# A change to a kernel

A Trainium2 kernel in raw Bass. Each change is traced through the code before it is run; then its result is given, and at the end why.

## The inputs

From the reference program:

~~~python
D_MODEL = 2048
BATCH = 1
SEQ = 256
DEPTH = 1
MIX_WIDTH = D_MODEL
ATTN_WIDTH = MIX_WIDTH // 2
SSM_WIDTH = MIX_WIDTH - ATTN_WIDTH
ATTN_HEAD_DIM = 128
ATTN_HEADS = ATTN_WIDTH // ATTN_HEAD_DIM
MOBA_BLOCK = 256
MOBA_TOPK = 3
Q_CHUNK = 32
SSM_HEAD_DIM = 64
SSM_HEADS = SSM_WIDTH // SSM_HEAD_DIM
SSM_GROUPS = 2
SSM_HEADS_PER_GROUP = SSM_HEADS // SSM_GROUPS
SSM_STATE = 128
SSM_CONV = 4
SSD_CHUNK = 128
XBC_WIDTH = SSM_WIDTH + 2 * SSM_GROUPS * SSM_STATE
IN_COLS = 3 * ATTN_WIDTH + SSM_WIDTH + XBC_WIDTH + SSM_HEADS
SPLIT_POINTS = (ATTN_WIDTH, 2 * ATTN_WIDTH, 3 * ATTN_WIDTH,
                3 * ATTN_WIDTH + SSM_WIDTH, 3 * ATTN_WIDTH + SSM_WIDTH + XBC_WIDTH)
D_FF = 5632
FFN_CONV = 3
EPS = 1e-6
ATTN_WIDTH_2 = D_MODEL // 2
HEAD_DIM_ATTN = 128
N_HEADS_ATTN = ATTN_WIDTH_2 // HEAD_DIM_ATTN
DILATION_PATTERNS = ((128, 1), (512, 4), (2048, 16))
RET_WIDTH = D_MODEL // 2
N_HEADS_RET = 4
RET_V_DIM = RET_WIDTH // N_HEADS_RET
RET_CHUNK = 128
def setup_inputs(seed=0):
    out = dict(first_inputs(seed))
    for name, value in second_inputs(seed + 1).items():
        if name != "x":
            out[name + "_2"] = value
    return out
def setup_inputs(seed=0):
    import zlib
    import numpy as np
    out = dict(_drawn_inputs(seed))
    spreads = {}
    factors = {'norm1_w': 2.876,
     'q_norm_w': 8.0,
     'k_norm_w': 8.0,
     'ssm_conv_b': 3.1,
     'ssm_norm_w': 4.646,
     'norm2_w': 4.511,
     'ffn_conv_b': 4.483,
     'norm_gain_2': 8.0,
     'b_ada_2': 4.977,
     'ret_decay_logit_f_2': 21.984,
     'final_gain_2': 23.03,
     'ret_decay_logit_b_2': 26.032}
    for name, (base, spread) in spreads.items():
        noise = np.random.default_rng([zlib.crc32(name.encode()), seed]).standard_normal(out[name].shape)
        drawn = base * np.exp(spread * noise) if base else spread * noise
        out[name] = __import__('jax').numpy.asarray(drawn.astype(out[name].dtype))
    for name, factor in factors.items():
        out[name] = (out[name] * factor).astype(out[name].dtype)
    return out
~~~

## The kernel

This version passes the check below. Parts that the changes do not touch are left out, as marked.

~~~python
from contextlib import ExitStack
import concourse.bass as bass
from concourse import mybir
F32 = mybir.dt.float32
F32R = mybir.dt.float32r
ALU = mybir.AluOpType
ACT = mybir.ActivationFunctionType
AX_X = mybir.AxisListType.X
P = 128
S = 256
D = 2048
DT = D // P
EPS = 1e-6
SCALE = float(P) ** -0.5
HEADS = 8
SSM_HEADS = 16
FF_TILES = 44
FF_GROUPS = FF_TILES // 4
RET_HEADS = 4
RAW = 8
SPLIT = 4
LEAD = 4
B_IN, B_OUT, B_FF = 0, 11, 15
B_IN2 = B_FF + 3 * FF_GROUPS
B_OUT2 = B_IN2 + 14
BLOCKS = B_OUT2 + 4
G_IN, G_OUT, G_FF = 0, 11, 15
# ... lines 28 to 34 stand in the diff
NAT, NAT2 = (9, 10), (6, 7, 10, 13)
CONVERTED = (80, 81, 82, 83, 87, 91)
OUT_TILES = [8, 9, 10, 11, 12, 13, 14, 15, 0, 1, 2, 3, 4, 5, 6, 7]
OUT_UNITS = ([(0, k) for k in range(5)] + [(1, k) for k in range(5)] + [(0, 5), (1, 5)] + [(0, 6), (0, 7), (1, 6), (1, 7)]
# ... lines 39 to 45 left out
COLS = dict(norm1=16, norm2=16, ssm_norm=8, q_norm=1, k_norm=1, gain2=16, final=16, b_ada=48,
            d_skip=8, ssm_conv=12 * 5, ffn_conv=88 * 4, dt_bias=1, a_log=1, decay=8, eps=1)
# ... lines 48 to 51 left out
N_PARAMS = _n
ADA_TILES = 3 * D // P
ADA_STEP = 4
ADA_FIRST = ADA_TILES - ADA_STEP * (FF_GROUPS - 1)
def build(nc, xT, weights, w_dt, w_ada, c_rows, params, const1, const2, rows, outT):
    ctx = ExitStack()
    with ctx:
        at = [(nc.sbuf_base + 127) // 128 * 128]
        def place(name, shape, dtype=F32, offset=None):
            size = 4
            for n in shape[1:]:
                size *= n
            if offset is None:
                offset = at[0]
                at[0] += (size + 31) // 32 * 32
            t = nc.alloc_sbuf_tensor_at(name, shape, dtype, offset=offset)
            return t, offset + (size + 31) // 32 * 32
        def sem(name):
            return ctx.enter_context(nc.semaphore(name))
        X, _ = place("X", [P, DT, S])
        raw, _ = place("raw", [P, RAW, 1024])
        whi, _ = place("whi", [P, SPLIT, 1024], F32R)
        wlo, _ = place("wlo", [P, SPLIT, 1024], F32R)
        at[0] += 192
        gh, _ = place("gh", [P, DT, S], F32R)
        at[0] += 0
        gl, _ = place("gl", [P, DT, S], F32R)
        at[0] += 192
        prm, _ = place("prm", [P, N_PARAMS])
        cst, _ = place("cst", [P, 3 * P + 32])
        rb, _ = place("rb", [P, S])
        small, _ = place("small", [P, 512])
        modT, _ = place("modT", [P, 48])
        ones, ident, tri, ident32 = cst[:, 0:P], cst[:, P:2 * P], cst[:, 2 * P:3 * P], cst[:, 3 * P:]
        ada_at = at[0]
        ada_w, _ = place("ada_w", [P, 2, D])
        c_act, _ = place("c_act", [P, D])
        area = at[0]
        QKVZ, o = place("QKVZ", [P, 32, S], offset=area)
        U, o = place("U", [P, 12, S + 3], offset=o)
        mask, o = place("mask", [P, 3 * P], offset=o)
        conv_acc, _ = place("conv_acc", [P, 4, S], offset=o)
        SB1, o = place("SB1", [P, 2, 2, S], offset=o)
        PTS1, o = place("PTS1", [P, 2, 2, S], offset=o)
        VS1, o = place("VS1", [P, 2, 2, P], offset=o)
        assert o <= nc.sbuf_usable_end, (o, nc.sbuf_usable_end)
        EM, e = place("EM", [P, SSM_HEADS, 3, P], offset=ada_at)
        HSQ, o1 = place("HSQ", [P, 4, 2, S], offset=ada_at)
# ... lines 100 to 106 stand in the diff
        DTW, o = place("DTW", [P, 6, S + 8], offset=o)
        XD, o = place("XD", [P, 2, D // 2], offset=late)
        CB, o = place("CB", [P, 2, 3, P], offset=o)
        assert o <= area + 1024 * 32
        SQY = [buf[:, :, :, :].rearrange("p a b s -> p (a b) s") for buf in (PTS1, SB1)]
        YB = VS1[:, :, :, :].rearrange("p a b s -> p a (b s)")
        UG, o = place("UG", [P, 4, S + 2], offset=area)
        UV, o = place("UV", [P, 4, S + 2], offset=o)
        CG, o = place("CG", [P, 4, S], offset=o)
        CV, o = place("CV", [P, 4, S], offset=o)
        ah, o = place("ah", [P, 4, S], F32R, offset=o)
        al, o = place("al", [P, 4, S], F32R, offset=o)
        SQX2, o = place("SQX2", [P, 2, 4, S], offset=o)
        ah2, o = place("ah2", [P, 4, S], F32R, offset=o)
        al2, o = place("al2", [P, 4, S], F32R, offset=o)
        TH, _ = place("TH", [P, 8, S], offset=area)
        QB, o = place("QB", [P, 56, S], offset=ada_at)
        c2, o = place("c2", [P, 6, 2, S], offset=o)
        DM, o = place("DM", [P, RET_HEADS, 2, S], offset=o)
        SB2, o = place("SB2", [P, 2, 2, S], offset=o)
        PTS2, o = place("PTS2", [P, 2, 2, S], offset=o)
        VS2, o = place("VS2", [P, 2, 2, P], offset=o)
# ... lines 129 to 131 left out
        SQX4, _ = place("SQX4", [P, 2, 4, S], offset=ada_at)
        PS = ctx.enter_context(nc.psum_tensor("PS", [P, 8, 512], F32))
        def col(name, i=0, n=1):
            return prm[:, AT[name] + i:AT[name] + i + n]
        own = PS[:, 4:8, 0:S]
        rcol = small[:, 228:232].rearrange("p (k c) -> p k c", k=2)
# ... lines 138 to 161 left out
        s_warm = sem("s_warm")
# ... lines 163 to 166 left out
        s_sq, s_sum, s_ss, s_root, s_rb = (sem("s_sq"), sem("s_sum"), sem("s_ss"), sem("s_root"), sem("s_rb"))
        s_dve, s_act = sem("s_dve"), sem("s_act")
# ... lines 169 to 197 left out
        s_rcol, s_icol, s_spread, s_gain = sem("s_rcol"), sem("s_icol"), sem("s_spread"), sem("s_gain")
# ... lines 199 to 201 left out
        def _(sp):
            for j in range(RAW):
                if j < len(X_PARTS):
                    part = slice(*X_PARTS[j])
                    sp.dma_start(X[:, part, :], xT[:, part, :]).then_inc(s_x[j], 16)
# ... lines 207 to 212 left out
            for n, (first, tiles) in enumerate(FINAL):
                sp.wait_ge(s_fin, n + 1)
                sp.dma_start(outT[:, first:first + tiles, :], X[:, first:first + tiles, :]).then_inc(s_out, 16)
            sp.wait_ge(s_pool, 1)
            sp.dma_start(outT[:, 0:4, :], X[:, 0:4, :]).then_inc(s_out, 16)
            sp.wait_ge(s_fin, len(FINAL) + 2)
            sp.dma_start(outT[:, 12:16, :], X[:, 12:16, :]).then_inc(s_out, 16)
            sp.wait_ge(s_out, 16 * (len(FINAL) + 2))
        @block.gpsimd
        def _(pool):
# ... lines 223 to 230 left out
            pool.wait_ge(s_qk, HEADS)
            for b in range(2):
                pool.dma_start(ada_w[:, b, :], w_ada[b, :, :]).then_inc(s_adaw[b], 16)
            with pool.Fori(1, ADA_TILES // 2) as i:
# ... lines 235 to 240 left out
            x = X[:, 0:4, :]
            pool.tensor_tensor(x, x, rb[:, :].unsqueeze(1).to_broadcast([P, 4, S]), ALU.mult).then_inc(s_pool, 1)
        @block.scalar
        def _(act):
            links = [0]
            def link(ins):
                links[0] += 1
                ins.then_inc(s_act, 1)
                act.wait_ge(s_act, links[0])
            def split(blk, j):
                blk, j = blk + j // RAW, j % RAW
                act.wait_ge(s_raw[j], blk * 16 + 16)
                act.wait_ge(s_used, blk * RAW + j + 1)
                act.activation(whi[:, j % SPLIT, :], raw[:, j, :], ACT.Copy).then_inc(s_hi, 1)
            def group(blk):
                for j in range(8):
                    split(blk, LEAD + j)
            def squares(k, c, buf):
                if k == 3 and c == 2:
# ... lines 260 to 269 stand in the diff
                    act.activation(near_tile(k, t), X[:, 12 + t, :], ACT.Square).then_inc(s_sq, 1)
                    if k == 3 and t < 3:
                        gained(12 + t, SQUARES[k] + 4 + t)
            def gained(t, squared):
                act.wait_ge(s_sq, squared)
                act.activation(X[:, t, :], X[:, t, :], ACT.Copy, scale=col("final", t)).then_inc(s_gain, 1)
            def root(k, n):
                act.wait_ge(s_ss, k + 1)
                act.activation(rb[:, :], PS[:, 4, 0:S], ACT.Sqrt, bias=col("eps"), scale=1.0 / n).then_inc(s_root, 1)
            def column_root(k):
                act.wait_ge(s_ss, k + 1)
                act.activation(rcol[:, k - 2, :], PS[:, 2 * late_par[k - 2], 0:2], ACT.Sqrt, bias=col("eps"),
                               scale=1.0 / D).then_inc(s_rcol, 1)
            def scaled_hi(name, first, end):
                for t in range(first, end):
                    act.activation(gh[:, t, :], X[:, t, :], ACT.Copy, scale=col(name, t)).then_inc(s_gh, 1)
            act.dma_start(prm[:, 0:DT], params[:, 0:DT]).then_inc(s_prm, 16)
            act.wait_ge(s_prm, 16)
            act.activation(small[:, 240:241], prm[:, 0:1], ACT.Copy).then_inc(s_warm, 1)
            for u in range(DT // 2):
                for c in range(len(X_PARTS)):
                    if X_PARTS[c][0] == 2 * u:
# ... lines 292 to 297 stand in the diff
                if u == 3:
                    act.dma_start(prm[:, DT:], params[:, DT:]).then_inc(s_prm2, 16)
                if u == 4:
                    act.dma_start(cst[:, :], const1[:, 0:3 * P + 32]).then_inc(s_cst, 16)
                if u == 5:
                    act.dma_start(mask[:, :], const1[:, 3 * P + 32:]).then_inc(s_mask, 16)
            def ssm_base(g, t):
# ... lines 305 to 308 left out
                act.activation(conv_acc[:, t, :], U[:, 4 * g + t, 3:3 + S], ACT.Identity,
                               bias=col("ssm_conv", w), scale=col("ssm_conv", w + 4)).then_inc(s_base, 1)
# ... lines 311 to 313 left out
            def gate_silu(buf, at, evac, signal):
                act.wait_ge(s_evac, evac)
                act.activation(buf[:, at:at + 4, :], buf[:, at:at + 4, :], ACT.Silu).then_inc(signal, 1)
            def head_squares(b, k):
# ... lines 318 to 322 left out
                first = (Q1 if b else Q0) + 4 * k
                act.activation(HSQ[:, :, k, :], QKVZ[:, first:first + 4, :], ACT.Square).then_inc(s_nsq, 1)
            def head_root(b):
# ... lines 326 to 328 left out
                act.activation(HRT[:, :, :], PS[:, 7, :].rearrange("p (c d) -> p c d", c=2), ACT.Sqrt,
                               bias=col("eps"), scale=1.0 / P).then_inc(s_nrt, 1)
            def attention(step, h, layer):
                H = layer * HEADS + h
                SB, PTS = (SB2, PTS2) if layer else (SB1, PTS1)
                if step == 1:
                    act.wait_ge(s_nm, H + 1)
                    for b in range(2):
                        k = 2 * (h % 2) + b
                        rows = SB[:, h % 2, b, :] if layer else seen(h, b)
                        act.activation(rows, rows, ACT.Exp, bias=small[:, k:k + 1],
                                       accum_out=small[:, 4 + k:5 + k]).then_inc(s_exp, 1)
# ... lines 341 to 350 left out
                if step == 6 and layer == 0:
                    act.wait_ge(s_pv, H + 1)
                    if h < 4:
                        act.activation(QKVZ[:, Q0 + h, :], PS[:, 6, 0:S], ACT.Copy).then_inc(s_ahi, 1)
# ... lines 355 to 362 left out
                    if 0 <= step < 7:
                        attention(step, h, layer)
            def converted(k, buf, a, b):
# ... lines 366 to 377 stand in the diff
                        ssm_silu(g)
                if n == 13:
                    act.wait_ge(s_sp, 1)
                    act.activation(DTW[:, 2, :], DTW[:, 1, :], ACT.Exp, scale=-1.0).then_inc(s_spe, 1)
                    act.activation(small[:, 168:169], col("a_log"), ACT.Exp).then_inc(s_spe, 1)
# ... lines 383 to 389 stand in the diff
                    act.activation(ACUM[:, 2, :], PS[0:16, 7, S + P:2 * S], ACT.Copy).then_inc(s_at, 1)
                if n == 67:
                    act.wait_ge(s_crow, 16)
# ... lines 393 to 401 left out
                for g in range(2):
                    if n == 53 + g:
                        act.wait_ge(s_yo, 16)
                        act.activation(SQY[g], QKVZ[:, Z + 4 * g:Z + 4 * g + 4, :], ACT.Square).then_inc(s_ysq, 1)
                    if n == 57:
                        act.wait_ge(s_ysum, g + 1)
                        act.activation(YB[:, g, :], PS[:, 6 + g, 0:S], ACT.Sqrt, bias=col("eps"), scale=1.0 / 512
                                       ).then_inc(s_yrt, 1)
                for b in range(2):
                    if n - NORMS[b] in (-2, -1):
                        head_squares(b, n - NORMS[b] + 2)
                    if n == NORMS[b]:
                        head_root(b)
                if n in CONVERTED:
                    act.wait_ge(s_yn, 8)
                    k = CONVERTED.index(n)
                    if k >= 4:
                        act.wait_ge(s_ahi, 2 * k - 6)
# ... lines 420 to 427 stand in the diff
                split(B_OUT, LEAD + s)
                slot1(IN_SLOTS + s)
                if s in (13, 15, 23, 31):
                    c = (13, 15, 23, 31).index(s)
                    act.wait_ge(s_evac, G_OUT + c + 3)
                    squares(1, c, SQX2)
                if 24 <= s < 30:
                    scaled_hi("norm2", 2 * (s - 24), 2 * (s - 24) + 2)
            scaled_hi("norm2", 12, DT)
# ... lines 437 to 450 left out
            split(B_FF + 1, LEAD)
# ... lines 452 to 458 left out
            def ffn(i):
                blk = i * 3 + (B_FF - 1)
                grp = i * 6 + (G_FF - 4)
                silu_at, hi_at = (2, 6) if i is first else (0, 3)
                for j in range(8):
                    if j or i is not first:
                        split(blk, LEAD + j)
# ... lines 466 to 469 left out
                split(blk + 1, LEAD)
                act.wait_ge(s_evac, grp + 3)
                ffn_base(i, False)
                for j in range(1, 8):
                    split(blk + 1, LEAD + j)
                split(blk + 2, LEAD)
                act.wait_ge(s_evac, grp + 4)
                ffn_base(i, True)
                for j in range(1, 8):
                    split(blk + 2, LEAD + j)
                    if i is last and j == 2:
                        ffn_silu(i)
                    if i is last and j == 5:
                        ffn_hi(i, ah2)
            first, last = 1, FF_GROUPS - 1
            ffn(first)
            with act.Fori(2, last) as i:
# ... lines 487 to 500 stand in the diff
                act.activation(gh[:, t, :], TH[:, t % 8, :], ACT.Identity, bias=modT[:, t:t + 1]).then_inc(s_gh, 1)
                if t in TURNS:
                    split(B_IN2 - 1, LEAD + 6 + TURNS.index(t))
            act.dma_start(c2[:, :, :, :], const2).then_inc(s_c2, 16)
            def slot2(n):
                if n in (16, 17):
                    gate_silu(QB, ZA2 + 4 * (n - 16), G_IN2 + 2 + 2, s_zs)
                if n in (32, 33):
                    gate_silu(QB, ZR2 + 4 * (n - 32), G_IN2 + 4 + 2, s_zs)
                if n in (36, 38, 40, 42):
# ... lines 511 to 515 left out
                    for k in range(2):
                        act.activation(E12[:, k, :, :], c2[:, 2 + k, :, :], ACT.Exp,
                                       scale=small[:, 248 + 4 * k + r:249 + 4 * k + r]).then_inc(s_de, 1)
                for r in range(RET_HEADS):
                    step = n - (RET0 + 2 * r)
                    if step == 3:
# ... lines 522 to 524 left out
                        act.activation(SQR[:, r % 2, :, :], PTS2[:, r % 2, :, :], ACT.Square
                                       ).then_inc(s_rsq, 1)
                    if step == 6:
                        act.wait_ge(s_rsum, r + 1)
                        act.activation(VS2[:, r % 2, :, :], PS[:, 7, 0:S].rearrange("p (c d) -> p c d", c=2), ACT.Sqrt,
                                       bias=col("eps"), scale=1.0 / S).then_inc(s_rrt, 1)
# ... lines 531 to 536 left out
            for n in range(IN2_SLOTS):
                if n >= len(TURNS) - 2:
                    split(B_IN2, LEAD + n)
                if n % 8 == 7:
                    g = n // 8
                    act.wait_ge(s_used, 8 * B_IN2 + n + 1 + SPLIT)
                    act.activation(QB[:, 4 * g:4 * g + 4, :], acc_tiles((G_IN2 + g) % 2), ACT.Copy).then_inc(s_evac, 1)
# ... lines 544 to 557 left out
            act.wait_ge(s_spread, 3)
            act.activation(rb[:, :], own[:, 0, :], ACT.Copy).then_inc(s_copy, 1)
        @block.vector
        def _(dve):
            links = [0]
            def link(ins):
                links[0] += 1
                ins.then_inc(s_dve, 1)
                dve.wait_ge(s_dve, links[0])
            def split(blk, j):
                blk, j = blk + j // RAW, j % RAW
                dve.wait_ge(s_hi, blk * RAW + j + 1)
                dve.tensor_tensor(wlo[:, j % SPLIT, :], raw[:, j, :], whi[:, j % SPLIT, :].bitcast(F32),
                                  ALU.subtract).then_inc(s_lo, 1)
            def group(blk):
                for j in range(8):
                    split(blk, LEAD + j)
# ... lines 575 to 577 left out
            def add_to_x(last, grp, par, first):
                finished(last, grp)
                x = X[:, first:first + 4, :]
                dve.tensor_tensor(x, acc_tiles(par), x, ALU.add).then_inc(s_evac, 1)
            def scaled_lo(base, name, first, end):
                for t in range(first, end):
                    dve.wait_ge(s_gh, base + t + 1)
                    dve.scalar_tensor_tensor(gl[:, t, :], X[:, t, :], col(name, t), gh[:, t, :].bitcast(F32),
                                             ALU.mult, ALU.subtract).then_inc(s_gl, 1)
            def sum_chunk(k, c, buf):
# ... lines 588 to 594 stand in the diff
                dve.tensor_tensor(buf[:, 0, 0, :], buf[:, 0, 0, :], buf[:, 0, 1, :], ALU.add).then_inc(s_fold, 1)
            def near(k, t, buf, count):
                dve.wait_ge(s_sq, SQUARES[k] + 4 + t)
                dve.wait_ge(s_near, count)
                dve.wait_ge(s_fold, k + 1)
                dve.tensor_tensor(buf[:, 0, 0, :], buf[:, 0, 0, :], near_tile(k, t), ALU.add).then_inc(s_near, 1)
            def column_inverse(k):
                dve.wait_ge(s_rcol, k - 1)
                dve.reciprocal(rcol[:, k - 2, :], rcol[:, k - 2, :]).then_inc(s_icol, 1)
                dve.wait_ge(s_spread, k - 1)
            def inverse_root(k):
                dve.wait_ge(s_root, k + 1)
                dve.reciprocal(rb[:, :], rb[:, :]).then_inc(s_rb, 1)
# ... lines 608 to 610 left out
            for u in range(DT // 2):
                for t in (2 * u, 2 * u + 1):
                    dve.wait_ge(s_gh, t + 1)
                    dve.scalar_tensor_tensor(gl[:, t, :], X[:, t, :], col("norm1", t), gh[:, t, :].bitcast(F32),
                                             ALU.mult, ALU.subtract).then_inc(s_gl, 1)
                split(B_IN, u)
# ... lines 617 to 645 left out
            def dt_steps(n):
# ... lines 647 to 658 left out
                if n == 14:
                    dve.wait_ge(s_spe, 1)
                    dve.tensor_scalar(W[3], W[2], 1.0, None, ALU.add).then_inc(s_sp, 1)
# ... lines 662 to 674 left out
                if n == 16:
                    dve.wait_ge(s_spe, 2)
                    dve.tensor_scalar(W[3][:, 0:S], W[1][:, 0:S], small[:, 168:169], -1.0, ALU.mult, ALU.mult).then_inc(s_la, 1)
                if n == 20:
                    dve.wait_ge(s_dtr, 1)
                    dve.tensor_copy(small[:, 16:48], PS[:, 5, 0:32]).then_inc(s_dts, 1)
                    dve.tensor_copy(small[:, 88:120], PS[:, 5, 32:64]).then_inc(s_dts, 1)
            NB = small[:, 176:224].rearrange("p (k h) -> p k h", k=3)
            def bias_steps():
# ... lines 684 to 688 left out
                dve.tensor_tensor(NB[:, 1, :], PS[:, 7, 32:48], NB[:, 0, :], ALU.add).then_inc(s_nb, 1)
# ... lines 690 to 718 left out
            def ssm_out(j):
# ... lines 720 to 723 left out
                dve.scalar_tensor_tensor(YB[:, j % 2, :], U[:, j, 3:3 + S], col("d_skip", j), PS[:, 6 + j % 2, 0:S],
                                         ALU.mult, ALU.add).then_inc(s_yo, 1)
# ... lines 726 to 734 left out
            def head_inverse(b):
                dve.wait_ge(s_nrt, b + 1)
                dve.reciprocal(HRT[:, :, :], HRT[:, :, :]).then_inc(s_inv, 1)
            def q_factors(b):
                dve.wait_ge(s_rq, b + 1)
                if b == 0:
                    dve.tensor_tensor(qk_norm, col("q_norm"), col("k_norm"), ALU.mult).then_inc(s_rqc, 1)
# ... lines 742 to 744 left out
            def k_norm(h):
                dve.wait_ge(s_kb, h // 4 + 1)
                dve.wait_ge(s_rqc, 1)
                t = QKVZ[:, head_tile(K0, K1, h), :]
                dve.scalar_tensor_tensor(t, t, qk_norm, PS[:, 5 + h % 4 // 2, S * (h % 2):S * (h % 2) + S],
                                         ALU.mult, ALU.mult).then_inc(s_qk, 1)
            def attention(step, h, layer):
                H = layer * HEADS + h
                SB = SB2 if layer else SB1
                if step == 0:
# ... lines 755 to 763 left out
                    if layer:
                        dve.scalar_tensor_tensor(SB[:, h % 2, :, :], PS[:, 4, :].rearrange("p (c d) -> p c d", c=2),
                                                 SCALE, SB[:, h % 2, :, :], ALU.mult, ALU.add).then_inc(s_sb, 1)
# ... lines 767 to 769 left out
                    else:
                        dve.wait_ge(s_rqc, 2 + h // 4)
                        for c, at in enumerate((slice(0, P), slice(P, 3 * P))):
                            ins = dve.scalar_tensor_tensor(seen(h, c), PS[:, 4, at], q_col(h, c), mask[:, at],
# ... lines 774 to 777 left out
                        dve.tensor_reduce(small[:, k + 1:k + 2], seen(h, 1), AX_X, ALU.max, negate=True).then_inc(s_nm, 1)
                if step == 1:
                    k = 2 * (h % 2)
                    dve.wait_ge(s_exp, 2 * H + 2)
                    link(dve.reciprocal(small[:, 8 + k:10 + k], small[:, 4 + k:6 + k]))
                    for b in range(2):
                        rows = SB[:, h % 2, b, :] if layer else seen(h, b)
                        dve.tensor_scalar(rows, rows, small[:, 8 + k + b:9 + k + b], None, ALU.mult).then_inc(s_pn, 1)
# ... lines 786 to 802 left out
            def converted(k, before, buf, a, b):
                src = a + 2 * k if k < 4 else b + 2 * (k - 4)
                dve.wait_ge(s_gh, before + k + 1)
# ... lines 806 to 825 stand in the diff
                    spread_x(n - 24)
                if n in (32, 33):
                    masked(n - 32)
# ... lines 829 to 834 left out
                if n in (54, 55):
                    dve.wait_ge(s_ysq, n - 53)
                    y = SQY[n - 54]
                    link(dve.tensor_tensor(y[:, 0:2, :], y[:, 0:2, :], y[:, 2:4, :], ALU.add))
                    dve.tensor_tensor(y[:, 0, :], y[:, 0, :], y[:, 1, :], ALU.add).then_inc(s_yf, 1)
                if n in (58, 59):
                    ssm_norm(n - 58)
# ... lines 842 to 852 stand in the diff
            def ada_first(k):
                if k == 0:
                    dve.wait_ge(s_c, 1)
                dve.wait_ge(s_adaw[k % 2], 16 * (k // 2 + 1))
# ... lines 857 to 868 stand in the diff
                    ssm_evac(0)
                if n % 8 == 7 and n > 7:
                    if n < 24:
# ... lines 872 to 875 left out
            for s in range(32):
                split(B_OUT, LEAD + s)
# ... lines 878 to 880 left out
                if s in (13, 15, 23, 31):
                    c = (13, 15, 23, 31).index(s)
                    add_to_x(8 * B_OUT + s, G_OUT + c, (G_OUT + c) % 2, 4 * c)
                    if 0 < c < 3:
                        sum_chunk(1, c, SQX2)
                if 24 <= s < 30:
                    scaled_lo(DT + 6, "norm2", 2 * (s - 24), 2 * (s - 24) + 2)
            scaled_lo(DT + 6, "norm2", 12, DT)
# ... lines 889 to 894 left out
            def ffn_taps(i, val, t):
# ... lines 896 to 899 left out
                dve.scalar_tensor_tensor(dst[:, t, :], src[:, t, 1:1 + S], prm[:, bass.ds(k + 2, 1)], dst[:, t, :],
                                         ALU.mult, ALU.add).then_inc(s_ftap, 1)
                dve.wait_ge(s_ftap, i * 16 + (2 * (n + t) + 1))
                dve.scalar_tensor_tensor(dst[:, t, :], src[:, t, 0:S], prm[:, bass.ds(k + 1, 1)], dst[:, t, :],
                                         ALU.mult, ALU.add).then_inc(s_ftap, 1)
# ... lines 905 to 929 left out
            first, last = 1, FF_GROUPS - 1
# ... lines 931 to 936 left out
            def ffn(i):
# ... lines 938 to 959 left out
                for j in range(8):
                    split(blk + 2, LEAD + j)
                    if j % 2:
                        add_to_x(unit + (16 + j), grp + (2 + j // 2), (G_FF + j // 2) % 2, 4 * (j // 2))
                    if i is last and j == 5:
                        ffn_lo(i, ah2, al2)
                    taps = 0 if i is last else 2
                    if taps <= j < taps + 4:
                        ffn_taps(i, True, j - taps)
                    if i is last and j == 4:
                        ffn_product(i)
            ffn(first)
            with dve.Fori(2, last) as i:
# ... lines 973 to 975 left out
            link(dve.tensor_tensor(modT[:, :], modT[:, :], col("b_ada", 0, 48), ALU.add))
            dve.scalar_tensor_tensor(modT[:, 16:32], modT[:, 16:32], 1.0, col("gain2", 0, 16), ALU.add, ALU.mult
                                     ).then_inc(s_mt, 1)
            def last_add(t):
                if t < 3:
                    dve.wait_ge(s_own, t + 1)
                else:
                    finished(8 * B_IN2 - 1, G_IN2 - 1)
                dve.tensor_tensor(X[:, 12 + t, :], own[:, t, :], X[:, 12 + t, :], ALU.add).then_inc(s_tile, 1)
            for d in range(2):
# ... lines 986 to 1010 stand in the diff
                        dve.wait_ge(s_gl, 2 * DT + 10 + t - 7)
                    dve.scalar_tensor_tensor(TH[:, t % 8, :], X[:, t, :], modT[:, 16 + t:17 + t], spread(2),
                                             ALU.mult, ALU.mult).then_inc(s_h, 1)
                if t:
                    k = t - 1
                    dve.wait_ge(s_gh, 2 * DT + 6 + k + 1)
                    dve.scalar_tensor_tensor(gl[:, k, :], TH[:, k % 8, :], modT[:, k:k + 1], gh[:, k, :].bitcast(F32),
                                             ALU.add, ALU.subtract).then_inc(s_gl, 1)
                    if k in TURNS:
                        split(B_IN2 - 1, LEAD + 6 + TURNS.index(k))
            def decays(r):
# ... lines 1022 to 1024 left out
                for k in range(2):
                    dve.tensor_tensor(E12[:, k, :, :], E12[:, k, :, :], c2[:, 4 + k, :, :], ALU.mult).then_inc(s_dve, 1)
                links[0] += 2
                dve.wait_ge(s_dve, links[0])
                dve.tensor_tensor(DM[:, r, :, :], E12[:, 0, :, :], E12[:, 1, :, :], ALU.add).then_inc(s_dm, 1)
# ... lines 1030 to 1050 left out
            def slot2(n):
                if n in (36, 38, 40, 42):
                    decays((n - 36) // 2)
                for r in range(RET_HEADS):
# ... lines 1055 to 1059 left out
                    if step == 3:
                        dve.wait_ge(s_rsq, r + 1)
                        both = SQR[:, r % 2, :, :]
                        dve.tensor_tensor(both[:, 0, :], both[:, 0, :], both[:, 1, :], ALU.add).then_inc(s_rf, 1)
# ... lines 1064 to 1073 left out
            for s in range(32):
# ... lines 1075 to 1077 left out
                if s in (13, 15, 23, 31):
# ... lines 1079 to 1083 left out
                    for t in range(4):
# ... lines 1085 to 1092 left out
                        dve.scalar_tensor_tensor(X[:, k, :], acc[:, t, :], modT[:, 32 + k:33 + k], X[:, k, :], ALU.mult,
                                                 ALU.add).then_inc(s_tile if c == 3 else s_part, 1)
# ... lines 1095 to 1109 left out
        def _(pe):
# ... lines 1111 to 1140 left out
            def product_high_first(out, need):
                for kt in range(2):
                    pe.wait_ge(s_gh, 2 * DT + 6 + kt + 1)
# ... lines 1144 to 1163 left out
            def group(unit, j0, units, grp, par, hi, lo, need):
                pe.wait_ge(s_evac, grp + 1)
                for u in range(units):
                    pe.wait_ge(s_lo, unit + (u + 1))
                    if need is not None:
                        pe.wait_ge(s_gl, need(2 * u + 1))
                    product((j0 + u) % SPLIT, acc_tiles(par), (2 * u, 2 * u + 1), u == 0, u == units - 1, hi, lo)
            def last_pair(b, kts, first, unit, hi, lo):
                for t in range(4):
                    for u in range(2):
                        if t == 0:
                            pe.wait_ge(s_lo, unit + u + 1)
                        for half in range(2):
                            kt = kts[2 * u + half]
                            w = slice(512 * half + P * t, 512 * half + P * t + P)
                            pe.matmul(own[:, t, :], whi[:, b + u, w], hi[:, kt, :], start=first and u == 0 and half == 0,
# ... lines 1180 to 1184 left out
                        if t == 3:
                            mm.then_inc(s_used, 1)
                    if t < 3:
# ... lines 1188 to 1194 stand in the diff
                        pe.wait_ge(s_near, 2 * (k - 1))
                    else:
                        src = near_tile(k, t)
                        pe.wait_ge(s_sq, SQUARES[k] + 4 + t)
                    for c in range(2):
                        mm = pe.matmul(at[:, c:c + 1], src[:, P * c:P * c + P], ones[:, 0:1], start=(n == 0 and c == 0),
                                       stop=(n == len(order) - 1), skip_group_check=True)
                mm.then_inc(s_ss, 1)
                pe.wait_ge(s_icol, k - 1)
                for out in (spread(k), own[:, 0, :])[0:k - 1]:
                    for c in range(2):
                        mm = pe.matmul(out[:, P * c:P * c + P], rcol[:, k - 2, c:c + 1].to_broadcast([P, P]), ident,
                                       start=(c == 0), stop=(c == 1), skip_group_check=True)
                    mm.then_inc(s_spread, 1)
                if k == 2:
# ... lines 1210 to 1216 stand in the diff
                g, u = n // 8, n % 8
                if u == 0:
                    pe.wait_ge(s_evac, grp + g + 1)
                if blk == B_IN and n < FIRST:
# ... lines 1221 to 1223 left out
                if g in (NAT if blk == B_IN else NAT2):
                    product_nat(n % SPLIT, (grp + g) % 2, (2 * u, 2 * u + 1), u == 0, u == 7)
                    return
                if blk == B_IN2 and n == 0:
# ... lines 1228 to 1239 left out
            def sum_squares(k, buf):
                pe.wait_ge(s_fold, k + 1)
                if k:
                    pe.wait_ge(s_root, k)
                pe.matmul(PS[:, 4, 0:S], ones, buf[:, 0, 0, :], start=True, stop=True).then_inc(s_ss, 1)
# ... lines 1245 to 1248 left out
            def attention(step, h, layer):
# ... lines 1250 to 1259 left out
                if step == 4:
                    if layer:
                        pe.wait_ge(s_rrt, RET_HEADS)
                    else:
                        pe.wait_ge(s_qk, HEADS)
# ... lines 1265 to 1275 left out
            def scores(h, layer, q, k, parts):
                H = layer * HEADS + h
                for c in parts:
                    if c == 0:
                        if layer:
                            pe.wait_ge(s_evac, (G_IN2 + 10 if h < 4 else G_IN2 + 13) + 2)
# ... lines 1282 to 1289 left out
            def weighted(h, layer, PTS, v, parts):
                H = layer * HEADS + h
                for b in parts:
                    if b == 1:
                        pe.wait_ge(s_pts, H + 1)
                        if layer:
                            pe.wait_ge(s_evac, (G_IN2 + 11 if h < 4 else G_OUT2) + 2)
# ... lines 1297 to 1300 left out
                        if not layer and h:
                            pe.wait_ge(s_ahi, h)
                            if h > 4:
                                pe.wait_ge(s_gl, DT + 6 + h - 4)
                    first = 0 if layer else P * b
                    mm = pe.matmul(PS[:, 6, first:S], v(b, P * (h % 4)), PTS[:, h % 2, b, 0:S - first],
# ... lines 1307 to 1309 left out
            def first_heads(n):
                def head(step):
                    h, odd = divmod(n - ATT0 - step, 2)
                    return h if not odd and 0 <= h < HEADS else None
                new, mid, old = head(0), head(4), head(6)
                if mid is not None:
                    attention(4, mid, 0)
                for part in range(2):
                    if new is not None:
                        scores(new, 0, QKVZ[:, head_tile(Q0, Q1, new), :], QKVZ[:, head_tile(K0, K1, new), :], (part,))
                    if old is not None:
                        weighted(old, 0, PTS1, values(QKVZ, V0 if old < 4 else V1, P), (1 - part,))
            def attention_slot(n, b, h0, heads, layer):
                for h in reversed(range(h0, h0 + heads)):
                    step = n - (b + 2 * (h - h0))
# ... lines 1325 to 1331 stand in the diff
                    pe.wait_ge(s_wdtn, 1)
                    for kt in range(DT):
                        g = 32 * (kt % 4)
                        mm = pe.matmul(PS[g:g + 32, 5, 0:S], wdt[:, kt, :], X[:, kt, :], start=(kt < 4), stop=(kt >= DT - 4),
# ... lines 1336 to 1340 left out
                if n == 20:
                    pe.wait_ge(s_la, 1)
                    for k, src in enumerate((W1, W3)):
                        for c in range(2):
# ... lines 1345 to 1351 stand in the diff
                    pe.matmul(PS[:, 7, 32:48], ones, LA[:, 0, :], start=True, stop=True)
                    pe.wait_ge(s_rb, 1)
                    for c in range(2):
                        pe.matmul(PS[:, 7, 48 + c:49 + c], rb[:, P * c:P * c + P], ident[:, 0:1], start=True, stop=True)
# ... lines 1356 to 1358 left out
                if 24 <= n < 32 and n % 2:
                    pe.wait_ge(s_silu, 2)
                    for j in (n - 25, n - 24):
                        if j >= 2:
                            pe.wait_ge(s_xd, 2 * j - 2)
                        for c in range(2):
                            mm = pe.transpose(PS[:, 4 + j % 2, P * c:P * c + P], U[:, j, 3 + P * c:3 + P * c + P], ident)
# ... lines 1366 to 1392 left out
                for b in range(2):
                    if n == NORMS[b]:
# ... lines 1395 to 1397 left out
                        else:
                            pe.wait_ge(s_yrt, 2)
                        for h in range(4):
# ... lines 1401 to 1407 stand in the diff
                        mm.then_inc(s_rq, 1)
                        if b:
                            pe.wait_ge(s_qk, 4 * b)
                        for h in range(4):
                            mm = pe.matmul(PS[:, 5 + h // 2, S * (h % 2):S * (h % 2) + S],
                                           ident[:, 32 * h:32 * h + 1].to_broadcast([P, P]), HRT[:, 1, :], start=True, stop=True,
# ... lines 1414 to 1419 stand in the diff
                stream_in(B_IN, G_IN, n, lambda kt: kt + 1)
                slot1(n)
            for s in range(32):
                stream_out(B_OUT, G_OUT, s, DT)
                slot1(IN_SLOTS + s)
            need_ff = lambda kt: DT + 10 + kt + 1
            whole(B_FF, G_FF, G_FF % 2, need_ff)
            sum_squares(1, SQX2)
            whole(B_FF + 1, G_FF + 1, (G_FF + 1) % 2, need_ff)
            def down(i, unit, grp, hi=ah, lo=al):
# ... lines 1430 to 1451 stand in the diff
                    if step == 0:
                        pe.wait_ge(s_evac, G_IN2 + 8 + 2)
                        if r:
# ... lines 1455 to 1493 left out
def kernel(**inputs):
# ... lines 1495 to 1520 left out
    table = dict(norm1=_cols(a["norm1_w"][0]), norm2=_cols(a["norm2_w"][0]), ssm_norm=_cols(a["ssm_norm_w"][0]),
# ... lines 1522 to 1526 left out
                 eps=np.full((P, 1), EPS, f))
# ... lines 1528 to 1552 left out
~~~

## The check

Each version is built for the chip and then run in the instruction-level simulator with its race detector on. The run must end, and the outputs must be finite and agree with the reference within bounds. A version can fail by a data race, a semaphore race, a deadlock, NaN or inf, wrong values, a read of memory that it has not written, or a refusal by the build. The simulator fills memory that was never written with NaN and refuses most reads of bytes that still belong to an earlier tile.

## Change 1, to the kernel above

~~~diff
--- before.py
+++ after.py
@@ -28,7 +28,7 @@
 G_IN2 = G_FF + 6 * FF_GROUPS
 G_OUT2 = G_IN2 + 14
 IN_SLOTS, IN2_SLOTS = 8 * 11, 8 * 14
-NORMS = (62, 74)
+NORMS, SPREADS = (62, 74), (66, 77)
 ATT0, ATT2, ATT3, RET0 = 78, 84, 108, 64
 Z, Q0, K0, Q1, K1, V0, V1 = 0, 8, 12, 16, 20, 24, 28
 ZA2, ZR2, QR2, KR2, VR2, Q02, K02, V02, Q12, K12, V12 = 0, 8, 16, 20, 24, 32, 36, 40, 44, 48, 52
@@ -100,7 +100,7 @@
         HRT, _ = place("HRT", [P, 2, S], offset=o1)
         assert e <= area
         ACUM, _ = place("ACUM", [SSM_HEADS, 3, P], offset=area + 1024 * Q0)
-        SQX1, _ = place("SQX1", [P, 2, 4, S], offset=area + 1024 * Q0)
+        SQX1, _ = place("SQX1", [P, 4, 4, S], offset=area + 1024 * Q0)
         late = area + 1024 * Q1
         wdt, o = place("wdt", [P, DT, 32], offset=late)
         DTG, o = place("DTG", [P, S], offset=o)
@@ -260,10 +260,10 @@
                     act.activation(small[:, 241:242], col("eps"), ACT.Sqrt).then_inc(s_warm, 1)
                 if k == 2 and c == 3:
                     act.wait_ge(s_al, FF_GROUPS)
-                elif c >= 2:
+                elif c >= 2 and k:
                     act.wait_ge(s_sum, SUMS[k] + c - 1)
                 if c < 3 or k < 2:
-                    act.activation(buf[:, (c > 0) * 1, :, :], X[:, 4 * c:4 * c + 4, :], ACT.Square).then_inc(s_sq, 1)
+                    act.activation(buf[:, (c > 0) * 1 if k else c, :, :], X[:, 4 * c:4 * c + 4, :], ACT.Square).then_inc(s_sq, 1)
                     return
                 for t in range(4):
                     act.wait_ge(s_tile, 4 * (k - 2) + t + 1)
@@ -292,6 +292,8 @@
                         act.wait_ge(s_x[c], 16)
                 for t in (2 * u, 2 * u + 1):
                     act.activation(gh[:, t, :], X[:, t, :], ACT.Copy, scale=col("norm1", t)).then_inc(s_gh, 1)
+                if u in (4, 6):
+                    squares(0, (u - 4) // 2, SQX1)
                 split(B_IN, u)
                 if u == 2:
                     act.dma_start(wdt[:, :, :], w_dt).then_inc(s_wdt, 16)
@@ -366,12 +368,10 @@
                 src = a + 2 * k if k < 4 else b + 2 * (k - 4)
                 act.activation(gh[:, 2 * k:2 * k + 2, :], buf[:, src:src + 2, :], ACT.Copy).then_inc(s_gh, 1)
             def slot1(n):
-                if n < 4:
-                    squares(0, n, SQX1)
-                if n == 8:
+                if n == 9:
                     root(0, D)
                 for g in range(3):
-                    j = n - 8 * g - (8 if g else 9)
+                    j = n - 8 * g - (8 if g else 10)
                     if 0 <= j < 4:
                         ssm_base(g, j)
                     if j == 6:
@@ -383,7 +383,7 @@
                 if n == 14:
                     act.wait_ge(s_sp, 2)
                     act.activation(DTW[:, 4, :], DTW[:, 3, :], ACT.Ln).then_inc(s_spl, 1)
-                if n == 22:
+                if n == 23:
                     act.wait_ge(s_ac, 1)
                     act.activation(ACUM[:, 0:2, :], PS[0:16, 7, S:2 * S].rearrange("p (k l) -> p k l", k=2), ACT.Copy
                                    ).then_inc(s_at, 1)
@@ -420,8 +420,11 @@
                     converted(k, QKVZ, Z, Q0)
                 attention_slot(n, ATT0, 0, 8, 0)
             act.wait_ge(s_prm2, 16)
+            for c in (2, 3):
+                squares(0, c, SQX1)
+                split(B_IN, DT // 2 + c - 2)
             for n in range(IN_SLOTS):
-                if n >= DT // 2 - LEAD:
+                if n >= DT // 2 - LEAD + 2:
                     split(B_IN, LEAD + n)
                 slot1(n)
             for s in range(32):
@@ -487,14 +490,16 @@
                 ffn(i)
             ffn(last)
             for d in range(4):
-                if d < 3:
+                if d < 2:
                     split(B_IN2 - 1, LEAD + 2 * d)
                     split(B_IN2 - 1, LEAD + 2 * d + 1)
-                if d == 2:
-                    act.activation(small[:, 241:242], col("eps"), ACT.Sqrt).then_inc(s_warm, 1)
+                if d in (1, 2):
+                    split(B_IN2 - 1, LEAD + 3 + d)
                 if d < 3:
                     act.wait_ge(s_evac, G_IN2 - 4 + d + 3)
                 squares(2, d, SQX2)
+                if d == 2:
+                    act.activation(small[:, 241:242], col("eps"), ACT.Sqrt).then_inc(s_warm, 1)
             column_root(2)
             for t in range(DT):
                 act.wait_ge(s_h, t + 1)
@@ -588,7 +593,7 @@
                 dve.wait_ge(s_sq, SQUARES[k] + c + 1)
                 if c > 1:
                     dve.wait_ge(s_sum, SUMS[k] + c - 1)
-                dve.tensor_tensor(buf[:, 0, :, :], buf[:, 0, :, :], buf[:, 1, :, :], ALU.add).then_inc(s_sum, 1)
+                dve.tensor_tensor(buf[:, 0, :, :], buf[:, 0, :, :], buf[:, 1 if k else c, :, :], ALU.add).then_inc(s_sum, 1)
             def fold(k, c, buf):
                 dve.wait_ge(s_sum, SUMS[k] + c)
                 link(dve.tensor_tensor(buf[:, 0, 0:2, :], buf[:, 0, 0:2, :], buf[:, 0, 2:4, :], ALU.add))
@@ -806,20 +811,16 @@
                 dve.tensor_tensor(gl[:, 2 * k:2 * k + 2, :], buf[:, src:src + 2, :], gh[:, 2 * k:2 * k + 2, :].bitcast(F32),
                                   ALU.subtract).then_inc(s_gl, 1)
             def slot1(n):
-                if 1 <= n < 4:
-                    sum_chunk(0, n, SQX1)
-                if n == 3:
-                    fold(0, 3, SQX1)
                 if n == 5:
                     dve.wait_ge(s_wdt, 16)
                     dve.tensor_tensor(wdt[:, :, :], wdt[:, :, :], col("norm1", 0, DT).unsqueeze(2).to_broadcast([P, DT, 32]),
                                       ALU.mult).then_inc(s_wdtn, 1)
                 for g in range(3):
-                    j = n - 8 * g - (9 if g else 10)
+                    j = n - 8 * g - (9 if g else 11)
                     if 0 <= j < 4:
                         ssm_taps(g, j)
                 dt_steps(n)
-                if n == 23:
+                if n == 24:
                     bias_steps()
                 if 24 <= n < 32 and n % 2:
                     spread_x(n - 25)
@@ -842,11 +843,11 @@
                 for b in range(2):
                     if n == NORMS[b] + 1:
                         head_inverse(b)
-                    if n == NORMS[b] + 3:
+                    if n == SPREADS[b]:
                         q_factors(b)
-                    if n - NORMS[b] in (3, 4):
+                    if n - SPREADS[b] in (0, 1):
                         for h in range(2):
-                            k_norm(4 * b + 2 * (n - NORMS[b] - 3) + h)
+                            k_norm(4 * b + 2 * (n - SPREADS[b]) + h)
                 if n in CONVERTED:
                     converted(CONVERTED.index(n), DT, QKVZ, Z, Q0)
                 attention_slot(n, ATT0, 0, 8, 0)
@@ -857,12 +858,17 @@
                 w = ada_w[:, k % 2, :]
                 dve.scalar_tensor_tensor(w, w, 1.0, c_act[:, :], ALU.mult, ALU.mult, accum_out=modT[:, k:k + 1]
                                          ).then_inc(s_ada, 1)
+            for c in (1, 2, 3):
+                sum_chunk(0, c, SQX1)
+                if c < 3:
+                    split(B_IN, DT // 2 + c - 1)
+            fold(0, 3, SQX1)
             for n in range(IN_SLOTS):
-                if n >= DT // 2 - LEAD:
+                if n >= DT // 2 - LEAD + 2:
                     split(B_IN, LEAD + n)
                 if n == 64:
                     dve.wait_ge(s_mask, 16)
-                if n == 8:
+                if n == 9:
                     inverse_root(0)
                     dve.wait_ge(s_rb, 1)
                     dve.wait_ge(s_ready, 1)
@@ -986,25 +992,29 @@
                 split(B_IN2 - 1, LEAD + 2 * d)
                 split(B_IN2 - 1, LEAD + 2 * d + 1)
                 add_to_x(8 * (B_IN2 - 1) + 2 * d + 1, G_IN2 - 4 + d, (G_IN2 - 4 + d) % 2, 4 * d)
+            split(B_IN2 - 1, LEAD + 4)
             sum_chunk(2, 1, SQX2)
+            add_to_x(8 * (B_IN2 - 1) + 5, G_IN2 - 2, (G_IN2 - 2) % 2, 8)
             fold(2, 1, SQX2)
-            add_to_x(8 * (B_IN2 - 1) + 5, G_IN2 - 2, (G_IN2 - 2) % 2, 8)
             last_add(0)
-            split(B_IN2 - 1, LEAD + 4)
-            last_add(1)
             dve.wait_ge(s_sq, SQUARES[2] + 3)
             link(dve.tensor_tensor(SQX2[:, 1, 0:2, :], SQX2[:, 1, 0:2, :], SQX2[:, 1, 2:4, :], ALU.add))
-            link(dve.tensor_tensor(SQX2[:, 1, 0, :], SQX2[:, 1, 0, :], SQX2[:, 1, 1, :], ALU.add))
+            last_add(1)
+            dve.tensor_tensor(SQX2[:, 1, 0, :], SQX2[:, 1, 0, :], SQX2[:, 1, 1, :], ALU.add).then_inc(s_dve, 1)
+            links[0] += 1
             last_add(2)
-            last_add(3)
+            dve.wait_ge(s_dve, links[0])
             dve.wait_ge(s_fold, 3)
             dve.tensor_tensor(SQX2[:, 0, 0, :], SQX2[:, 0, 0, :], SQX2[:, 1, 0, :], ALU.add).then_inc(s_near, 1)
             near(2, 0, SQX2, 1)
-            split(B_IN2 - 1, LEAD + 5)
+            last_add(3)
             dve.wait_ge(s_tile, 4)
             dve.sem_inc(s_evac, 1)
+            split(B_IN2 - 1, LEAD + 5)
             dve.wait_ge(s_mt, 1)
-            column_inverse(2)
+            dve.wait_ge(s_rcol, 1)
+            dve.reciprocal(rcol[:, 0, :], rcol[:, 0, :]).then_inc(s_icol, 1)
+            dve.wait_ge(s_spread, 1)
             for t in range(DT + 1):
                 if t < DT:
                     if t >= 8:
@@ -1188,7 +1198,7 @@
                         mm.then_inc(s_own, 1)
             def column_squares(k, buf):
                 at = PS[:, 2 * late_par[k - 2], 0:2]
-                order = (1, 2, 3, None) if k == 2 else (None, 2, 3)
+                order = (1, 2, None, 3) if k == 2 else (None, 2, 3)
                 for n, t in enumerate(order):
                     if t is None:
                         src = buf[:, 0, 0, :]
@@ -1210,7 +1220,7 @@
                     idle(2)
             def idle(n):
                 for _ in range(n):
-                    pe.matmul(PS[:, 4, 0:S], ident, cst[:, 0:S], start=True, stop=True)
+                    pe.matmul(PS[:, 4, 0:S], ident, cst[:, 16:16 + S], start=True, stop=True)
             def whole(blk, grp, par, need):
                 group(blk * 8, 0, 8, grp, par, gh, gl, need)
             def stream_in(blk, grp, n, need):
@@ -1325,7 +1335,7 @@
                     if 0 <= step < 7:
                         attention(step, h, layer)
             def slot1(n):
-                if n == 8:
+                if n == 9:
                     pe.wait_ge(s_cst, 16)
                     sum_squares(0, SQX1)
                 if n == 9:
@@ -1345,7 +1355,7 @@
                             mm = pe.transpose(PS[:, 5, 32 * k + 16 * c:32 * k + 16 * c + 16], src[0:16, P * c:P * c + P],
                                               ident[0:16, 0:16])
                     mm.then_inc(s_dtr, 1)
-                if n == 22:
+                if n == 23:
                     pe.wait_ge(s_dts, 2)
                     for c in range(2):
                         pe.matmul(PS[:, 7, 16 * c:16 * c + 16], tri, LA[:, c, :], start=True, stop=True)
@@ -1401,7 +1411,7 @@
                             mm = pe.matmul(PS[32 * h:32 * h + 32, 7, :], ones[:, 0:32], HSQ[:, h, :, :], start=True, stop=True,
                                            skip_group_check=True)
                         mm.then_inc(s_nr, 1)
-                    if n == NORMS[b] + 3:
+                    if n == SPREADS[b]:
                         pe.wait_ge(s_inv, b + 1)
                         for c in range(2):
                             mm = pe.transpose(PS[:, 7, P * c:P * c + P], HRT[:, 0, P * c:P * c + P], ident)
@@ -1414,6 +1424,8 @@
                                            skip_group_check=True)
                         mm.then_inc(s_kb, 1)
                 first_heads(n)
+                if n == ATT0 + 2 * HEADS + 5:
+                    idle(2)
             W1, W3 = DTW[:, 1, :], DTW[:, 3, :]
             LA = small[:, 88:120].rearrange("p (c h) -> p c h", c=2)
             for n in range(IN_SLOTS):
@@ -1430,22 +1442,15 @@
                 pe.wait_ge(s_al, i + 1)
                 for d in range(4 if hi is ah else 3):
                     group(unit + 2 * d, 2 * d, 2, grp + d, (G_FF + d) % 2, hi, lo, None)
-            def round_of(i):
+            with pe.Fori(1, FF_GROUPS) as i:
                 whole(i * 3 + (B_FF - 1), i * 6 + (G_FF - 4), G_FF % 2, need_ff)
                 whole(i * 3 + B_FF, i * 6 + (G_FF - 3), (G_FF + 1) % 2, need_ff)
-                if i is first:
-                    pe.wait_ge(s_root, 2)
-                    idle(2)
                 down(i - 1, i * 24 + 8 * (B_FF + 1), i * 6 + (G_FF - 2))
-            first = 1
-            round_of(first)
-            with pe.Fori(2, FF_GROUPS) as i:
-                round_of(i)
             down(FF_GROUPS - 1, 8 * (B_IN2 - 1), G_IN2 - 4, ah2, al2)
             last_pair(2, range(4), True, 8 * B_IN2 - 2, ah2, al2)
             column_squares(2, SQX2)
             def slot2(n):
-                if n == 2:
+                if n == 6:
                     idle(2)
                 for r in reversed(range(RET_HEADS)):
                     step = n - (RET0 + 2 * r)
~~~

### Trace

1. Hunks in order.
   - `SPREADS = (66, 77)` is a new pair of slots.
   - `SQX1` grows from `[P, 2, 4, S]` to `[P, 4, 4, S]`, at the same offset.
   - `squares`: for k = 0 the `s_sum` wait goes, and the chunk index becomes `c`.
   - ACT head loop: `squares(0, 0)` at u = 4 and `squares(0, 1)` at u = 6.
   - ACT `slot1`: squares removed; `root(0, D)` to slot 9; `ssm_base` and the `ACUM` copy one slot later.
   - ACT before the slots: squares 2 and 3 with two early splits.
   - ACT tail of the first layer: unit LEAD+4 split earlier; the Sqrt warm-up moves.
   - DVE `sum_chunk`, `slot1`, the q/k spread slots, and a pre-loop for the sums.
   - DVE tail: reordered adds, `s_near`, `s_evac`, and an inlined `column_inverse(2)`.
   - PE: `column_squares` order; `idle` operand; slots 8→9 and 22→23; `SPREADS`; a new `idle(2)` at slot 99; `round_of` folded into one loop with its `s_root` wait gone; `slot2` idle at 6.

2. Space and place of `SQX1`. It starts at `area + 1024 * Q0`. The constants give `Z, Q0, K0, Q1, K1, V0, V1 = 0, 8, 12, 16, 20, 24, 28`, so it starts at area + 8192.
   One chunk `[4, S]` in fp32 is 4·256·4 = 4096 bytes. Before, two chunks ended at area + 16384. Now chunk 0 is 8192 to 12288, chunk 1 is 12288 to 16384, chunk 2 is 16384 to 20480 and chunk 3 is 20480 to 24576.
   All of it stays inside `QKVZ` (32 KiB), so the build has room.

3. Does anything live at area + 16384 while the squares do? `late = area + 1024 * Q1` is area + 16384, and `wdt, o = place("wdt", [P, DT, 32], offset=late)` holds 16·32·4 = 2048 bytes, from 16384 to 18432. `DTG` follows with 1024 bytes.
   So chunk 2 of `SQX1` covers all of `wdt` and `DTG`. The old two-chunk buffer ended exactly where `wdt` begins.

4. Who writes `wdt`, and when? In the ACT head loop, `if u == 2: act.dma_start(wdt[:, :, :], w_dt).then_inc(s_wdt, 16)`. The only printed wait on that semaphore is DVE's `dve.wait_ge(s_wdt, 16)` at n = 5.
   The new ACT code after the head loop is `act.wait_ge(s_prm2, 16)`, then `squares(0, 2, SQX1)`. For k = 0 and c = 2 the guard `elif c >= 2 and k` is false, so no wait is made. The write goes to `buf[:, c, :, :]`, which is `SQX1[:, 2]`, bytes 16384 to 20480.

5. Could something still order that DMA before the ACT write? The `wdt` DMA and the `prm` DMA are separate, with separate semaphores. The Trainium skill's DMA page says completion is not FIFO per issuing engine, and that only the full increment of a DMA's semaphore shows its data landed. So `s_prm2` at 16 is not the `wdt` DMA's own full increment.
   The waits in `split(B_IN, u)` are on `s_raw` and `s_used`, fed by other DMAs and by the PE. DVE's `s_wdt` wait at n = 5 comes after `sum_chunk(0, 2, SQX1)`, which itself waits for the square. That wait therefore comes later than the ACT write and cannot order it.
   The DMA write of `wdt` and the ACT write of `SQX1[:, 2]` touch the same SBUF bytes with no wait on `s_wdt` between them.

6. What follows if the DMA lands first, as its early issue suggests? The squares of X tiles 8 to 11 replace the dt weights. DVE at n = 5 then scales those squares by `norm1` in place, and the PE takes them as `wdt[:, kt, :]` in the dt matmul. The values would be wrong too, though finite. If the DMA lands late, the sum of squares is wrong instead. Either way the two writes have no `s_wdt` wait between them.

7. Sums on DVE. `sum_chunk(0, c)` for c = 1, 2, 3 adds chunk c into chunk 0 with the `s_sum` wait for c > 1. The square of chunk c needs no wait on the sum, since each chunk has its own space. `fold(0, 3, SQX1)` then follows. The splits LEAD+4 and LEAD+5 become units 8 and 9 in both queues (`DT // 2 + c - 2` on ACT for c = 2, 3; `DT // 2 + c - 1` on DVE for c = 1, 2), and the slot loops start splitting at n = 6, which gives unit 10. The counts agree.
   Do these splits block on the PE? Unit 8 waits `s_used` for 9; with the initial `SPLIT` allowance implied by `8 * B_IN2 + n + 1 + SPLIT`, that is unit 4 used. The PE reaches unit 4 without needing the sum, so no cycle shows.

8. Slot moves 8→9 and 22→23. `sum_squares(0)` on the PE, `root(0, D)` on ACT and `inverse_root(0)` on DVE all move to 9, and the semaphores `s_fold`, `s_ss` and `s_root` keep their order. `ssm_base` and `ssm_taps` for g = 0 both shift by one. `bias_steps` moves to 24, after the PE at 23.

9. The tail at B_IN2−1. ACT splits unit LEAD+4 in d = 1, which needs unit 4 of the round used. PE group d = 2 uses it once group 0 is evacuated, and DVE has done that in its d = 0 trip. Unit LEAD+5 needs unit 5 of the same group.
   DVE takes LEAD+4 before adding group 2, and the split depends on no later DVE work. `near(2, 0, SQX2, 1)` needs the square of tile 0, which needs `s_tile` 1 from `last_add(0)`, already issued. `last_add(3)` follows, and PE order `(1, 2, None, 3)` waits for `s_near` 2 and then tile 3. No cycle.
   The plain `.then_inc(s_dve, 1)` with `links[0] += 1` is matched by `dve.wait_ge(s_dve, links[0])` before its result is used.

10. PE idles. `cst[:, 16:16 + S]` ends at 272 of 416 columns. The idle at 78 + 16 + 5 = 99 writes bank 4; the last layer-0 scores are made at slot 92, and head 7's weighted sum at 98 waits `s_pts` for it, after DVE's softmax reads. The removed `s_root` wait guarded the removed idle; the next printed write of bank 4 is `last_pair`, behind `s_lo` counts that DVE raises after its own root wait. These close.

11. Weighing. The overlap of `SQX1[:, 2]` with `wdt` is certain from the printed offsets, and the missing `s_wdt` wait on ACT likely makes it an unordered write pair. It lies in the first slots of the kernel, before any output value is compared. Wrong values from overwritten dt weights are the second effect. The forecast is a data race between the `wdt` DMA and the ACT square.

Verdict before the run: it fails with a data race (chance of passing: 4 in 100).

### Result

The version read memory that it had not written, or went out of bounds.

~~~text
RuntimeError: Attempt to read data for sbuf tensor wdt_74 (id: 31) accessed memory that's potentially conflicting with
  - SQX1_73 (line 67, 
~~~

## Trying a fix

Steps 3 to 6 already found this fault: the refused read of `wdt_74` names `SQX1_73`, the widened buffer lying over `wdt`; the message is cut after "line 67". A repair needs four chunks clear of `late`; starting at `area` ends them there, covering `DTG` and `DTW` too.

~~~diff
--- before.py
+++ after.py
@@ -101,5 +101,5 @@
         assert e <= area
         ACUM, _ = place("ACUM", [SSM_HEADS, 3, P], offset=area + 1024 * Q0)
-        SQX1, _ = place("SQX1", [P, 4, 4, S], offset=area + 1024 * Q0)
+        SQX1, _ = place("SQX1", [P, 4, 4, S], offset=area)
         late = area + 1024 * Q1
         wdt, o = place("wdt", [P, DT, 32], offset=late)
~~~

Four chunks of 4096 bytes now run from `area` to `area` + 16384, exactly where `wdt` begins. The new risk is the Z part of `QKVZ`: its evacuation likely follows the three groups for `U`, hence after slot 9, where ACT and DVE have waited through `s_ss` and `s_root` for the last read of `SQX1`. `ACUM` is also written after that. A left-out early user of Z, or a hidden fault in the reordered tail, remains possible but less likely. Chance of passing: 84 in 100.

The patched version passed the check.

The run confirms that the offset was the fault and shows no second one; the patched version was not run on a chip. The patch cures the overlap, adds no wait and keeps all four chunks. `DTG` and `DTW` were overlapped before the patch, by chunks 2 and 3; none of the buffers from `late` on is now. So "covering `DTG` and `DTW` too" holds only in the sense that the move clears them as well; the moved buffer does not lie over them. The buffer covers Z, Q0 and K0, and that these are evacuated later is a reading of left-out lines.

## Why change 1 failed

The refusal of bytes that belong to another tile is the check's own rule, and the first printed read is DVE's scaling at n == 5. Before the change, disjoint space alone protected these lines.

On a chip (not run), a square written last replaces the dt weights.

The trace in hindsight. Steps 2 to 6 reached the cause; step 11 chose the wrong label. It named "a data race between the `wdt` DMA and the ACT square" without asking how the checker treats two named tensors on the same bytes. The check's text printed it: the simulator "refuses most reads of bytes that still belong to an earlier tile". Step 6 already had DVE reading `wdt` at n = 5 after the square. The run reported the read, not a race.

Step 6's "squares of X tiles 8 to 11 replace the dt weights" is too broad: `wdt` holds 2048 bytes and each tile's squares take 1024, so only the squares of tiles 8 and 9 land on it, and those of tiles 10 and 11 fall on `DTG` and the start of `DTW`. Its "though finite" is shown by no printed line and no run. Step 6's "If the DMA lands late, the sum of squares is wrong instead" is too broad: that holds only if the DMA lands after the square and before `sum_chunk(0, 2, SQX1)` has read it.

Step 7 rests on an "initial `SPLIT` allowance implied by" a wait on `s_used`. The line that gives `s_used` its starting credit is not printed, so "unit 4 used" is an inference, though a consistent one, and the patched version passed with those splits in place.

To carry over. When a buffer placed at a hand-chosen offset grows or moves, compare its whole new range with every buffer that is in use at the same time, here `wdt` at `late`. If two names share bytes, look under this check also for the first read through the overwritten name before forecasting only a race.
